# A change to a kernel

A Trainium2 kernel in raw Bass for eight cores. Each change is traced through the code before it is run; then its result is given, and at the end why.

## The inputs

From the reference program:

~~~python
D_MODEL = 1024
BATCH = 16
SEQ = 256
DEPTH = 2
DEC_BATCH = 4
DEC_SEQ = 1024
PAST_LEN = 512
GRID_W = 64
HEAD_DIM = 64
N_Q_HEADS = D_MODEL // 128
N_KV_HEADS = 2
GROUP = N_Q_HEADS // N_KV_HEADS
WINDOW = 128
ATTN_BLOCK = 128
ROPE_THETA = 10000.0
ROPE_AXIS_DIM = HEAD_DIM // 2
LRU_WIDTH = D_MODEL // 2
LRU_BLOCKS = 8
LRU_BLOCK_DIM = LRU_WIDTH // LRU_BLOCKS
LRU_CONV = 4
LRU_C = 8.0
CONF_WIDTH = D_MODEL // 2
CONF_CONV = 31
N_BRANCH = 3
BRANCH_WIDTH = D_MODEL // 2
Q_WIDTH = N_Q_HEADS * HEAD_DIM
KV_WIDTH = N_KV_HEADS * HEAD_DIM
IN_WIDTH = Q_WIDTH + 2 * KV_WIDTH + LRU_WIDTH + 2 * CONF_WIDTH
IN_SPLITS = (Q_WIDTH, Q_WIDTH + KV_WIDTH, Q_WIDTH + 2 * KV_WIDTH, Q_WIDTH + 2 * KV_WIDTH + LRU_WIDTH)
D_FF = 2816
FFN_CONV = 3
N_MOD = 6
ALPHA = (2 * DEPTH) ** 0.25
BETA = (8 * DEPTH) ** -0.25
LN_EPS = 1e-5
NEG_INF = -1e30
def setup_inputs(seed: int = 0) -> dict:
    key = jax.random.key(seed)
    ks = iter(jax.random.split(key, 48))
    f32 = jnp.float32
    def nrm(shape, scale):
        return jax.random.normal(next(ks), shape, f32) * scale
    u = jax.random.uniform(next(ks), (DEPTH, 2, LRU_WIDTH), f32, 0.9, 0.999)
    a_base = u ** (1.0 / LRU_C)
    lru_lambda = jnp.log(a_base) - jnp.log1p(-a_base)
    D = D_MODEL
    return {
        'x_prompt': nrm((BATCH, SEQ, D), 1.0),
        'x_sample': nrm((DEC_BATCH, DEC_SEQ, D), 1.0),
        'cache_k': nrm((DEC_BATCH, DEPTH, PAST_LEN, N_KV_HEADS, HEAD_DIM), 1.0),
        'cache_v': nrm((DEC_BATCH, DEPTH, PAST_LEN, N_KV_HEADS, HEAD_DIM), 1.0),
        'state_lru': nrm((DEC_BATCH, DEPTH, 2, LRU_WIDTH), 0.5),
        'c': nrm((DEC_BATCH, D), 1.0),
        'c_ctx': nrm((D,), 1.0),
        'w_mod': nrm((DEPTH, D, N_MOD * D), 0.5 * D ** -0.5),
        'b_mod': nrm((DEPTH, N_MOD * D), 0.01),
        'w_in': nrm((DEPTH, D, IN_WIDTH), D ** -0.5),
        'attn_sink': nrm((DEPTH, N_Q_HEADS), 1.0),
        'lru_conv_w': nrm((DEPTH, LRU_CONV, LRU_WIDTH), LRU_CONV ** -0.5),
        'lru_conv_b': nrm((DEPTH, LRU_WIDTH), 0.02),
        'lru_wa': nrm((DEPTH, 2, LRU_BLOCKS, LRU_BLOCK_DIM, LRU_BLOCK_DIM), LRU_BLOCK_DIM ** -0.5),
        'lru_ba': nrm((DEPTH, 2, LRU_WIDTH), 0.02),
        'lru_wx': nrm((DEPTH, 2, LRU_BLOCKS, LRU_BLOCK_DIM, LRU_BLOCK_DIM), LRU_BLOCK_DIM ** -0.5),
        'lru_bx': nrm((DEPTH, 2, LRU_WIDTH), 0.02),
        'lru_lambda': lru_lambda,
        'conf_dw_w': nrm((DEPTH, CONF_CONV, CONF_WIDTH), CONF_CONV ** -0.5),
        'conf_dw_b': nrm((DEPTH, CONF_WIDTH), 0.02),
        'conf_ln_g': 1.0 + nrm((DEPTH, CONF_WIDTH), 0.02),
        'conf_ln_b': nrm((DEPTH, CONF_WIDTH), 0.02),
        'w_branch': nrm((DEPTH, N_BRANCH, BRANCH_WIDTH, D), BRANCH_WIDTH ** -0.5),
        'w_merge': nrm((DEPTH, D, N_BRANCH * D), D ** -0.5),
        'b_merge': nrm((DEPTH, N_BRANCH * D), 0.02),
        'w_out': nrm((DEPTH, D, D), BETA * D ** -0.5),
        'ln1_g': 1.0 + nrm((DEPTH, D), 0.02),
        'ln1_b': nrm((DEPTH, D), 0.02),
        'ffn_w_up': nrm((DEPTH, D, 2 * D_FF), D ** -0.5),
        'ffn_conv_w': nrm((DEPTH, FFN_CONV, 2 * D_FF), FFN_CONV ** -0.5),
        'ffn_conv_b': nrm((DEPTH, 2 * D_FF), 0.02),
        'ffn_w_down': nrm((DEPTH, D_FF, D), BETA * D_FF ** -0.5),
        'ln2_g': 1.0 + nrm((DEPTH, D), 0.02),
        'ln2_b': nrm((DEPTH, D), 0.02),
    }
~~~

## The kernel

This version passes the check below. Parts that the changes do not touch are left out, as marked.

~~~python
from contextlib import ExitStack
import numpy as np
import concourse.bass as bass
import concourse.mybir as mybir
from concourse.bass_utils import run_bass_kernel_spmd
F32 = mybir.dt.float32
BF16 = mybir.dt.bfloat16
AF = mybir.ActivationFunctionType
ALU = mybir.AluOpType
D = 1024
T = 1024
DEPTH = 2
NSEG = 4
SEG = 256
# ... lines 15 to 19 left out
NEGM = -30000.0
NSLOT = 4
# ... lines 22 to 27 left out
for _n, _w in [("bmod", 48), ("lcw", 16), ("lcb", 4), ("lba", 8), ("lbx", 8), ("llam", 8), ("cw", 124),
               ("cb", 4), ("clg", 4), ("clb", 4), ("bm", 24), ("l1g", 8), ("l1b", 8), ("fcw", 132),
               ("fcb", 44), ("l2g", 8), ("l2b", 8), ("sink", 8)]:
# ... lines 31 to 40 stand in the diff
        jl = max(4 * th, kb - 1)
        jh = min(4 * th + 3, kb + 1)
# ... lines 43 to 49 stand in the diff
        _m += 128 * (_jh - _jl + 1)
MASK_COLS = _m
class Sig:
# ... lines 53 to 60 left out
class Ins:
    def __init__(self, ins):
        self.ins = ins
    def then_inc(self, sig, event):
        sig.mark(event)
        if self.ins is not None:
            self.ins.then_inc(sig.sem, sig.step)
class Lane:
# ... lines 69 to 71 left out
    def wait_ge(self, sig, event):
        if self.e is None:
            return
        v = sig.value[event]
        if self.seen.get(sig, 0) < v:
            self.e.wait_ge(sig.sem, v)
            self.seen[sig] = v
    def matmul(self, out, lhsT, rhs, start, stop):
        return Ins(self.e and self.e.matmul(out, lhsT, rhs, start=start, stop=stop))
    def transpose(self, out, in_, identity):
        return Ins(self.e and self.e.transpose(out=out, in_=in_, identity=identity))
    def activation(self, out, in_, func, **kw):
        return Ins(self.e and self.e.activation(out=out, in_=in_, func=func, **kw))
    def tensor_tensor(self, out, in0, in1, op):
        return Ins(self.e and self.e.tensor_tensor(out=out, in0=in0, in1=in1, op=op))
    def tensor_scalar(self, out, in0, scalar1, op0, scalar2=0.0, op1=ALU.add):
        return Ins(self.e and self.e.tensor_scalar(out=out, in0=in0, scalar1=scalar1, scalar2=scalar2, op0=op0, op1=op1))
    def scalar_tensor_tensor(self, out, in0, scalar, in1, op0, op1):
        return Ins(self.e and self.e.scalar_tensor_tensor(out=out, in0=in0, scalar=scalar, in1=in1, op0=op0, op1=op1))
    def tensor_tensor_scan(self, out, data0, data1, initial, op0, op1):
# ... lines 92 to 97 stand in the diff
        return Ins(self.e and self.e.memset(ap, value))
    def dma_start(self, out, in_):
        return Ins(self.e and self.e.dma_start(out=out, in_=in_))
class Banks:
    def __init__(self):
        self.of = {}
        self.again()
    def again(self):
        self.held = {}
# ... lines 107 to 112 stand in the diff
        before = self.held.get(b)
        self.held[b] = group
        self.of[group] = b
        return before
def build_program():
# ... lines 118 to 120 left out
        return nc.dram_tensor(name, list(shape), dt, kind="ExternalInput").ap()
    def dout(name, shape, dt=F32):
        return nc.dram_tensor(name, list(shape), dt, kind="ExternalOutput").ap()
    def sb(name, shape, dt):
        return es.enter_context(nc.sbuf_tensor("sb_" + name, list(shape), dt))
# ... lines 126 to 152 left out
    identb = sb("identb", [128, 128], BF16)
# ... lines 154 to 157 left out
    flag = sb("flag", [128, 1], F32)
    ctxb = sb("ctxb", [128, 1], F32)
# ... lines 160 to 163 left out
    ropec = sb("ropec", [128, T], BF16)
    ropes = sb("ropes", [128, T], BF16)
    maskb = sb("maskb", [128, MASK_COLS], BF16)
    lruw = sb("lruw", [128, 16, 128], BF16)
    lrudg = sb("lrudg", [128, 16, 128], BF16)
    esink = sb("esink", [128, 8], F32)
# ... lines 170 to 173 left out
    attnT = sb("attnT", [128, 4, T], BF16)
    lruT = sb("lruT", [128, 4, T], BF16)
    confT = sb("confT", [128, 4, T], BF16)
    xbpad2 = sb("xbpad", [128, 4 * NSEG * XBP], BF16)
    xbpad = xbpad2[:, :].rearrange("p (c s t) -> p c s t", c=4, s=NSEG)
# ... lines 179 to 183 left out
    psum = es.enter_context(nc.psum_tensor("ps", [128, 8, 512], F32))
# ... lines 185 to 192 left out
    def af32(off, shape):
        n = int(np.prod(shape[1:]))
        return shaped(arena[0:shape[0], off // 4:off // 4 + n], shape[1:])
    def abf(off, shape):
        n = int(np.prod(shape[1:]))
        return shaped(arena_b[0:shape[0], off // 2:off // 2 + n], shape[1:])
    def halves(ap):
        return ap.rearrange("p (s t) -> p s t", s=2)
    def segs(ap):
        return ap.rearrange("p (s t) -> p s t", s=NSEG)
    def tsl(th):
        return slice(th * 512, (th + 1) * 512)
    def V(l, name, col=0, n=1):
        o = _VOFF[name] + col
# ... lines 207 to 227 stand in the diff
    Ab = af32(10240, [128, T])
    Sb = af32(14336, [128, T])
    Ib = af32(18432, [128, T])
# ... lines 231 to 262 left out
    wpos = {}
# ... lines 264 to 266 left out
        wpos[name] = len(wtiles)
# ... lines 268 to 272 left out
    def wt_win(l, j):
        c0, nc_ = WIN_TILES[j]
        wt_add(("win", l, j), [((8, nc_), slice(0, 8), slice(0, nc_), rows(win_d[l, :, c0:c0 + nc_]))])
    for l in range(DEPTH):
# ... lines 277 to 287 stand in the diff
                wt_mod(l + 1, j)
        for n in range(8):
            wt_add(("mg", l, n), [((24, 128), slice(b * 8, b * 8 + 8), slice(0, 128),
# ... lines 291 to 300 left out
    w_end = {}
# ... lines 302 to 305 left out
    def sig(name, step=1):
        sigs.append(Sig(es.enter_context(nc.semaphore(name)), step))
        return sigs[-1]
    ld = {n: sig("ld_" + n, 16) for n in ("ident", "vecs", "cond", "flag", "h0", "ropec", "ropes", "mask", "lruw")}
# ... lines 310 to 314 left out
    st_k = sig("st_k", 16)
    st_v = sig("st_v", 16)
    st_h = sig("st_h", 16)
    st_y = [sig("st_y%d" % i, 16) for i in range(8)]
    grp = sig("grp")
    pv_done = sig("pv_done")
    ln_sum = sig("ln_sum")
    by_act = sig("by_act")
    by_dve = sig("by_dve")
# ... lines 324 to 326 left out
    mod_ok = sig("mod_ok")
    h_ok = sig("h_ok")
    lam_act = sig("lam_act")
    lam_dve = sig("lam_dve")
# ... lines 331 to 340 stand in the diff
    lru_dve = sig("lru_dve")
    fin_ok = sig("fin_ok")
# ... lines 343 to 356 left out
    banks = Banks()
    MODB = 7
    def PB(b):
        return psum[:, b, :]
    def PG(group):
        return psum[:, banks.of[group], :]
    def PG2(group):
        b = banks.of[group]
        return psum[:, b:b + 2, :]
    def PGS(group):
        return PG2(group).rearrange("p b (s t) -> p (b s) t", s=2)
# ... lines 368 to 380 stand in the diff
    def pe_bank(pe, group, b):
        before = banks.take(group, b)
        if before in by_act.value:
            pe.wait_ge(by_act, before)
        if before in by_dve.value:
            pe.wait_ge(by_dve, before)
        return PB(b)
    def pe_pair_at(pe, group, b0):
        for b in (b0, b0 + 1):
            before = banks.held.get(b)
            if before in by_act.value:
                pe.wait_ge(by_act, before)
            if before in by_dve.value:
                pe.wait_ge(by_dve, before)
            banks.held[b] = group
        banks.of[group] = b0
        return psum[:, b0:b0 + 2, :]
    def pe_weights(pe, name):
# ... lines 399 to 427 stand in the diff
            ins.then_inc(grp, ("win", l, cname, th))
# ... lines 429 to 506 stand in the diff
                    ins = pe.matmul(ps, lrudg[:, k * 4 + c, :], xbpad[:, c, 2 * th:2 * th + 2, k:k + SEG],
                                    start=(k == 0), stop=(k == 3))
                ins.then_inc(grp, ("lc", l, c, th))
            for d in range(2):
                for gt in range(2):
                    for th in range(2):
                        pe.wait_ge(ld["lruw"], l)
# ... lines 514 to 529 left out
        ps = pe_bank(pe, ("fin", l), banks.turn())
# ... lines 531 to 534 left out
        ps = [pe_bank(pe, ("ln", l, tag, q), banks.turn()) for q in range(4)]
# ... lines 536 to 542 left out
    def pe_merge(pe, l):
        for n in range(8):
            wg = pe_weights(pe, ("mg", l, n))
            for th in range(2):
                for b in range(3):
                    ps = pe_bank(pe, ("G", l, n, th, b), banks.turn())
                    for kc in range(8):
                        ins = pe.matmul(ps, wg[:, b * 8 + kc, :], hT[:, kc, tsl(th)], start=(kc == 0), stop=(kc == 7))
                    ins.then_inc(grp, ("G", l, n, th, b))
# ... lines 552 to 558 stand in the diff
                        pe.wait_ge(conf_ok, (l, 3))
                    ps = pe_bank(pe, ("P", l, n, th, b), banks.turn())
# ... lines 561 to 565 left out
    def pe_sums(pe, l, tag, th, n):
        idx = th * 8 + n
# ... lines 568 to 576 left out
        for idx in range(16 + LN_LAG):
# ... lines 578 to 591 left out
        group = ("up", l, i, hv)
        if th == 0:
            pe_pair_at(pe, group, 4 * (i % 2) + 2 * hv)
        ps = PG2(group)
        co = hv * 256 + (i % 2) * 128
        for kc in range(8):
# ... lines 598 to 603 left out
        for th in range(2):
# ... lines 605 to 611 left out
        banks.i = 0
# ... lines 613 to 618 left out
        group = ("dn", l, n, th)
        if k0 == 0:
            pe_bank(pe, group, (th * 8 + n) % 4)
        for kc in range(k0, k1):
# ... lines 623 to 638 left out
        for idx in range(16 + LN_LAG):
# ... lines 640 to 681 left out
        for th in range(2):
# ... lines 683 to 691 left out
        idx = th * 8 + n
# ... lines 693 to 698 left out
        ps = PG(("ln", l, tag, th, 0))
# ... lines 700 to 707 left out
    def act_h(act, l, tag, th, c):
# ... lines 709 to 715 left out
        act.activation(hT[:, c, tsl(th)], z, AF.Identity, bias=gb[:, part, 1, c:c + 1],
                       scale=gb[:, part, 0, c:c + 1]).then_inc(h_ok, (l if part else l + 1, part, c, th))
    def act_x(act, l, tag, c):
        act.wait_ge(h_ok, (l, 1, c, 1) if tag == "1" else (l + 1, 0, c, 1))
        g, b_ = ("l1g", "l1b") if tag == "1" else ("l2g", "l2b")
        act.activation(xT[:, c, :], xT[:, c, :], AF.Identity, bias=V(l, b_, c, 1), scale=V(l, g, c, 1)).then_inc(xn_ok, (l, tag, c))
# ... lines 722 to 744 left out
    def act_prelude(act, l):
        act.activation(der[:, 40:48], V(l, "llam", 0, 8), AF.Exp, scale=-1.0).then_inc(lam_act, (l, "exp"))
        act.wait_ge(lam_dve, (l, "plus"))
        act.activation(der[:, 32:40], der[:, 40:48], AF.Ln).then_inc(lam_act, (l, "log"))
        act.activation(esink[:], V(l, "sink", 0, 8), AF.Exp).then_inc(sink_ok, l)
        if l == 0:
            act.wait_ge(mod_ok, (0, "A"))
            for th in range(2):
                act.wait_ge(by_dve, ("xt", 4 * th + 3, 1))
                act.wait_ge(by_act, ("xt", 4 * th + 3, 0))
# ... lines 755 to 798 stand in the diff
            for th in range(2):
                group = ("win", l, "g%d" % c, th)
# ... lines 801 to 803 left out
                act.activation(Sb[:, tsl(th)], PG(group), AF.Sigmoid).then_inc(by_act, group)
            for th in range(2):
                act.wait_ge(grp, ("lc", l, c, th))
                act.activation(xl[:, tsl(th)], PG(("lc", l, c, th)), AF.Identity,
                               bias=V(l, "lcb", c, 1)).then_inc(by_act, ("lc", l, c, th))
            for d in range(2):
# ... lines 810 to 813 left out
                for th in range(2):
                    for gt, dst, o in ((0, Rb, 48), (1, Ib, 56)):
                        group = ("gt", l, c, d, gt, th)
                        act.wait_ge(grp, group)
                        act.activation(dst[:, tsl(th)], PG(group), AF.Tanh, bias=der[:, o + d * 4 + c:o + 1 + d * 4 + c],
                                       scale=0.5).then_inc(by_act, group)
# ... lines 820 to 830 left out
    def act_conf(act, l):
        act.wait_ge(lru_ok, (l, 3))
        act_ln(act, l, "c", 4, lambda c: cvo[:, c, :], lambda c: (by_dve, ("cc", l, c, 1)), LN_EPS)
        for c in range(4):
            act.wait_ge(ln_dve, (l, "c", "norm", c))
            act.activation(confT[:, c, :], cvo[:, c, :], AF.Silu, bias=V(l, "clb", c, 1),
                           scale=V(l, "clg", c, 1)).then_inc(conf_ok, (l, c))
    def act_merge(act, l):
        for n in range(8):
            for th in range(2):
                it = n * 2 + th
                for b in range(3):
# ... lines 843 to 845 left out
                    act.activation(sgb[:, it % 2, b, :], PG(("G", l, n, th, b)), AF.Sigmoid,
                                   bias=V(l, "bm", b * 8 + n, 1)).then_inc(by_act, ("G", l, n, th, b))
# ... lines 848 to 889 left out
        dve.tensor_scalar(der[:, 0:8], modT[:, l, 8:16], 1.0, ALU.add).then_inc(mod_ok, (l, "A"))
# ... lines 891 to 896 left out
    def dve_mod_b(dve, l):
# ... lines 898 to 902 left out
        dve.tensor_scalar(der[:, 16:24], modT[:, l, 32:40], 1.0, ALU.add).then_inc(mod_ok, (l, "sc2"))
        dve.wait_ge(mod_ok, (l, "sc2"))
        dve.tensor_tensor(gb[:, 1, 0, :], der[:, 16:24], V(l, "l1g", 0, 8), ALU.mult)
        dve.tensor_tensor(gb[:, 1, 1, :], der[:, 16:24], V(l, "l1b", 0, 8), ALU.mult).then_inc(mod_ok, (l, "bs2"))
        dve.wait_ge(mod_ok, (l, "bs2"))
        dve.tensor_tensor(gb[:, 1, 1, :], gb[:, 1, 1, :], modT[:, l, 24:32], ALU.add).then_inc(mod_ok, (l, "B"))
    def dve_prelude(dve, l):
        dve.wait_ge(lam_act, (l, "exp"))
        dve.tensor_scalar(der[:, 40:48], der[:, 40:48], 1.0, ALU.add).then_inc(lam_dve, (l, "plus"))
# ... lines 912 to 975 stand in the diff
                dve.wait_ge(by_act, ("win", l, "g%d" % c, th))
                dve.tensor_tensor(upad[:, c, 2 * th:2 * th + 2, 15:15 + SEG], halves(PG(group)), halves(Sb[:, tsl(th)]),
                                  ALU.mult).then_inc(by_dve, group)
            dve.wait_ge(by_dve, ("win", l, "a%d" % c, 1))
            dve.tensor_scalar(upad[:, c, 1:4, 0:15], upad[:, c, 0:3, SEG:SEG + 15], flag[:, 0:1], ALU.mult)
            dve.tensor_scalar(upad[:, c, 0:3, SEG + 15:SEG + 30], upad[:, c, 1:4, 15:30], flag[:, 0:1],
                              ALU.mult).then_inc(uh_ok, (l, c))
# ... lines 983 to 985 left out
            for d in range(2):
# ... lines 987 to 998 left out
                for i, s in enumerate(range(NSEG) if d == 0 else range(NSEG - 1, -1, -1)):
                    lo, hi = s * SEG, (s + 1) * SEG
# ... lines 1001 to 1031 left out
        for th in range(2):
# ... lines 1033 to 1072 left out
        r_ = rstd2[:, th, :]
# ... lines 1074 to 1137 left out
        dve.tensor_scalar(ctxb[:], flag[:], -1.0, ALU.add, -NEGM, ALU.mult).then_inc(consts, "ctxb")
# ... lines 1139 to 1158 left out
    def pool_weights(pool, upto):
        while pool.tile <= min(upto, len(wtiles) - 1):
            i = pool.tile
            if i >= NSLOT:
                pool.wait_ge(grp, w_end.get(i - NSLOT))
            for shape, ks, ns, src in wtiles[i]:
                pool.dma_start(slot_view(i % NSLOT, *shape)[:, ks, ns], src).then_inc(w_in[i % NSLOT], i)
            pool.tile = i + 1
    def pool_use(pool, name, ahead=NSLOT - 1):
# ... lines 1168 to 1174 stand in the diff
            ins = pool.tensor_scalar(cdg[:, c % 2, k, :], identb[:], V(l, "cw", k * 4 + c, 1), ALU.mult)
        ins.then_inc(cdg_ok, (l, c))
    def pool_program(pool):
        pool.tile = 0
        pool_weights(pool, NSLOT - 1)
        pool.dma_start(ropec[:], ropec_d).then_inc(ld["ropec"], 0)
        pool.dma_start(ropes[:], ropes_d).then_inc(ld["ropes"], 0)
        pool.dma_start(maskb[:], maskb_d).then_inc(ld["mask"], 0)
# ... lines 1183 to 1185 left out
        pool.wait_ge(ld["vecs"], 0)
        for l in range(DEPTH):
            if l > 0:
                pool.wait_ge(grp, ("fin", l - 1))
# ... lines 1190 to 1204 stand in the diff
            pool.memset(upad[:, :, 3, SEG + 15:SEG + 30], 0.0).then_inc(pads, (l, "u", 1))
            for i in range(16):
                ins = pool.tensor_scalar(lrudg[:, i, :], identb[:], V(l, "lcw", i, 1), ALU.mult)
            ins.then_inc(lrudg_ok, l)
            for g in range(2):
# ... lines 1210 to 1225 stand in the diff
            for j in range(2):
                pool_use(pool, ("out", l, j))
            for c in range(NFF):
# ... lines 1229 to 1238 left out
    def sp_program(sp):
        sp.dma_start(ident[:], ident_d).then_inc(ld["ident"], 0)
        sp.dma_start(vecs[:], vecs_d.rearrange("l p n -> p l n")).then_inc(ld["vecs"], 0)
        sp.dma_start(condt[:], cond_d).then_inc(ld["cond"], 0)
        sp.dma_start(flag[:], flag_d).then_inc(ld["flag"], 0)
        sp.dma_start(h0t[:], h0_d).then_inc(ld["h0"], 0)
        for tb in range(8):
            sp.dma_start(XIN[tb], x_d[tb * 128:(tb + 1) * 128, :]).then_inc(xin_in[tb], 0)
        for l in range(DEPTH):
            sp.wait_ge(h_ok, (l, 0, 7, 1))
# ... lines 1249 to 1257 stand in the diff
        for tb in range(8):
            sp.wait_ge(by_act, ("yt", tb, 0))
            sp.wait_ge(by_dve, ("yt", tb, 1))
            sp.dma_start(y_d[tb * 128:(tb + 1) * 128, :], YT[tb]).then_inc(st_y[tb], 0)
        for l in range(DEPTH):
            sp.wait_ge(st_k, l)
            sp.wait_ge(st_v, l)
            sp.wait_ge(st_h, l)
# ... lines 1266 to 1293 left out
def _rope_tables(active):
    c = np.ones((128, T), np.float32)
    s = np.zeros((128, T), np.float32)
    if active:
# ... lines 1298 to 1301 left out
        for p in range(128):
# ... lines 1303 to 1308 left out
            c[p] = np.cos(ang)
            s[p] = -np.sin(ang) if jj < 16 else np.sin(ang)
# ... lines 1311 to 1318 stand in the diff
            off = MASK_OFF[(th, kb)]
            for j in range(jl, jh + 1):
                q = np.arange(128)[None, :]
                if sample:
                    ok = np.abs((kb * 128 + k) - (j * 128 + q)) <= 128
                else:
# ... lines 1325 to 1336 stand in the diff
    cols = []
# ... lines 1338 to 1357 stand in the diff
            c = int(name[2])
            cols.append(768 + c * 128 + np.arange(128))
# ... lines 1360 to 1365 left out
    cols = np.concatenate(cols)
# ... lines 1367 to 1404 left out
        sh[k] = np.ascontiguousarray(np.asarray(inp[k], np.float32))
    return sh
def make_in_maps(inp):
    sh = _prep_shared(inp)
    xs = np.asarray(inp["x_sample"], np.float32)
    xp = np.asarray(inp["x_prompt"], np.float32)
    ck = np.asarray(inp["cache_k"], np.float32)
# ... lines 1412 to 1420 left out
    for core in range(8):
# ... lines 1422 to 1459 left out
    for core in range(8):
# ... lines 1461 to 1472 left out
~~~

## The check

Each version is built for the chip and then run in the instruction-level simulator with its race detector on. The run must end, and the outputs must be finite and agree with the reference within bounds. A version can fail by a data race, a semaphore race, a deadlock, NaN or inf, wrong values, a read of memory that it has not written, or a refusal by the build. The simulator fills memory that was never written with NaN and refuses most reads of bytes that still belong to an earlier tile.

## Change 1, to the kernel above

~~~diff
--- before.py
+++ after.py
@@ -31,10 +31,11 @@
     _VOFF[_n] = _o
     _o += _w
 NV = _o
-WIN_CHUNKS = ["q0", "qp0", "q1", "qp1", "q2", "qp2", "q3", "qp3", "kA", "kAp", "kB", "kBp",
-              "v", "xb0", "xb1", "xb2", "xb3", "a0", "g0", "a1", "g1", "a2", "g2", "a3", "g3"]
+WIN_CHUNKS = ["kA", "v", "q0", "q1", "q2", "q3", "xb0", "xb1", "xb2", "xb3",
+              "a0", "g0", "a1", "g1", "a2", "g2", "a3", "g3"]
 NWIN = len(WIN_CHUNKS) * 128
-WIN_TILES = [(0, 512), (512, 512), (1024, 512), (1536, 128), (1664, 512), (2176, 512), (2688, 512)]
+WIN_TILES = [(0, 512), (512, 256), (768, 512), (1280, 512), (1792, 512)]
+SWAP16 = list(range(16, 32)) + list(range(16))
 def band_tiles(th):
     out = []
     for kb in range(max(0, 4 * th - 1), min(8, 4 * th + 5)):
@@ -43,7 +44,7 @@
         out.append((kb, jl, jh))
     return out
 MASK_OFF = {}
-_m = 512
+_m = 0
 for _th in range(2):
     for (_kb, _jl, _jh) in band_tiles(_th):
         MASK_OFF[(_th, _kb)] = _m
@@ -92,6 +93,8 @@
         return Ins(self.e and self.e.tensor_tensor_scan(out=out, data0=data0, data1=data1, initial=initial, op0=op0, op1=op1))
     def tensor_copy(self, out, in_):
         return Ins(self.e and self.e.tensor_copy(out=out, in_=in_))
+    def stream_shuffle(self, out, in_, mask):
+        return Ins(self.e and self.e.stream_shuffle(out=out, in_=in_, mask=mask))
     def reciprocal(self, out, in_):
         return Ins(self.e and self.e.reciprocal(out=out, in_=in_))
     def memset(self, ap, value):
@@ -107,6 +110,10 @@
         self.i = 0
     def turn(self):
         b = self.i % 7
+        self.i += 1
+        return b
+    def turn8(self):
+        b = self.i % 8
         self.i += 1
         return b
     def take(self, group, b):
@@ -207,21 +214,22 @@
         return vecs[:, l, o:o + n]
     XIN = [af32(i * 4096, [128, 1024]) for i in range(8)]
     qT = abf(0, [128, 4, T])
-    kz = abf(8192, [128, 4, T])
-    ktok = af32(16384, [128, 8, 128])
-    vtok = af32(20480, [128, 8, 128])
-    vaug = abf(24576, [128, 4, 8, 128])
-    ckf = af32(32768, [128, 4, 128])
-    cksf = af32(34816, [128, 4, 128])
-    ckz = abf(36864, [128, 4, 512])
-    cvaug = abf(40960, [128, 4, 4, 128])
-    NPT = 4
-    vraw = af32(45056, [128, T])
-    pt = abf(45056, [128, NPT, 512])
-    kraw = af32(49152, [128, T])
-    rd = af32(49152, [128, 2, 512])
-    rt1 = af32(53248, [128, 2, 512])
-    rt2 = af32(57344, [128, 2, 512])
+    kT = abf(8192, [128, 2, T])
+    ckT = abf(12288, [128, 2, 512])
+    NPT = 6
+    pt = [abf(16384 + i * 2048, [128, 2, 512]) for i in range(NPT)]
+    kraw = af32(16384, [128, T])
+    vraw = af32(20480, [128, T])
+    vaug = abf(28672, [128, 4, 8, 128])
+    cvaug = abf(36864, [128, 4, 4, 128])
+    ktok = af32(40960, [128, 8, 128])
+    vtok = af32(45056, [128, 8, 128])
+    ckf = af32(49152, [128, 4, 128])
+    cksf = af32(51200, [128, 4, 128])
+    rsh = (af32(14336, [128, 512]), af32(55296, [128, 512]))
+    rt1 = (af32(53248, [128, 512]), af32(57344, [128, 512]))
+    rd = af32(57344, [128, 512])
+    ob = af32(59392, [128, 512])
     xl = af32(0, [128, T])
     xlb = abf(4096, [128, T])
     Rb = af32(6144, [128, T])
@@ -277,11 +285,11 @@
         if l == 0:
             for j in range(4):
                 wt_mod(0, j)
-        for j in range(4):
+        for j in range(3):
             wt_win(l, j)
         for j in range(4, 12):
             wt_mod(l, j)
-        for j in range(4, 7):
+        for j in range(3, 5):
             wt_win(l, j)
         if l + 1 < DEPTH:
             for j in range(4):
@@ -331,10 +339,13 @@
     sink_ok = sig("sink_ok")
     lrudg_ok = sig("lrudg_ok")
     pads = sig("pads")
-    zeros = sig("zeros")
+    ones_ok = sig("ones_ok")
+    vaug_ok = sig("vaug_ok")
+    rope_ok = sig("rope_ok")
     rot_ok = sig("rot_ok")
     rd_ok = sig("rd_ok")
     xbh_ok = sig("xbh_ok")
+    attn_ok = sig("attn_ok")
     uh_ok = sig("uh_ok")
     xlb_ok = sig("xlb_ok")
     lru_act = sig("lru_act")
@@ -368,13 +379,13 @@
     def two(ap):
         return ap.rearrange("p (b t) -> p b t", b=2)
     att_tiles = []
-    for h in range(8):
+    for c in range(4):
         for th in range(2):
             tl = [("ctx", kc, 0, 0) for kc in range(4)] + [("band",) + bt for bt in band_tiles(th)]
             for ti, t_ in enumerate(tl):
-                att_tiles.append((h, th, ti, len(tl), t_))
+                att_tiles.append((c, th, ti, len(tl), t_))
     NT = len(att_tiles)
-    LAG = 3
+    LAG = 5
     LN_LAG = 3
     Z_AT = {"1": (0, 0, 0, 2, 1, 2, 1, 2), "2": (0, 0, 0, 2, 3, 3, 0, 0)}
     YT_AT = {14: (0, 1), 15: (2, 3)}
@@ -399,29 +410,29 @@
         i = wpos[name]
         pe.wait_ge(w_in[i % NSLOT], i)
         return wview(name)
-    def pe_mod(pe, l, j):
+    def pe_mod(pe, l, j, n4s=range(4)):
         wv = pe_weights(pe, ("mod", l, j))
         pe.wait_ge(scond_ok, 0)
-        if j == 0 and l > 0:
-            pe.wait_ge(mod_ok, (l - 1, "B"))
-            pe_bank(pe, ("mod", l, j), MODB)
-        elif j == 4:
-            pe.wait_ge(mod_ok, (l, "A"))
+        if n4s[0] == 0 and j == 0:
+            pe_bank(pe, ("mod", l, "A"), MODB)
+        elif n4s[0] == 0 and j == 4:
+            pe_bank(pe, ("mod", l, "B"), MODB)
         ps = PB(MODB)
-        for n4 in range(4):
+        for n4 in n4s:
             col = j * 4 + n4
             for kc in range(8):
                 ins = pe.matmul(ps[:, col:col + 1], wv[:, kc, n4 * 128:(n4 + 1) * 128], scond[:, kc:kc + 1],
                                 start=(kc == 0), stop=(kc == 7))
-        ins.then_inc(grp, ("mod", l, j))
-        w_end[wpos[("mod", l, j)]] = ("mod", l, j)
-    def pe_win(pe, l, cname, ths=(0, 1)):
+        if n4s[-1] == 3:
+            ins.then_inc(grp, ("mod", l, j))
+            w_end[wpos[("mod", l, j)]] = ("mod", l, j)
+    def pe_win(pe, l, cname, ths=(0, 1), turn=banks.turn):
         col = WIN_CHUNKS.index(cname) * 128
         j = [i for i, (c0, n_) in enumerate(WIN_TILES) if c0 <= col < c0 + n_][0]
         off = col - WIN_TILES[j][0]
         wv = pe_weights(pe, ("win", l, j))
         for th in ths:
-            ps = pe_bank(pe, ("win", l, cname, th), banks.turn())
+            ps = pe_bank(pe, ("win", l, cname, th), turn())
             for kc in range(8):
                 pe.wait_ge(h_ok, (l, 0, kc, th))
                 ins = pe.matmul(ps, wv[:, kc, off:off + 128], hT[:, kc, tsl(th)], start=(kc == 0), stop=(kc == 7))
@@ -429,78 +440,78 @@
         w_end[wpos[("win", l, j)]] = ("win", l, cname, 1)
     def pe_attn_in(pe, l):
         for th in range(2):
-            for cname in WIN_CHUNKS[:13]:
-                pe_win(pe, l, cname, (th,))
+            for cname in WIN_CHUNKS[:10]:
+                pe_win(pe, l, cname, (th,), banks.turn8)
         for name, raw in (("k", kraw), ("v", vraw)):
             for th in range(2):
                 pe.wait_ge(by_act, ("win", l, "kA" if name == "k" else "v", th))
-                ps = pe_bank(pe, ("tok", l, name, th), banks.turn())
+                ps = pe_bank(pe, ("tok", l, name, th), banks.turn8())
                 for q in range(4):
                     blk = th * 4 + q
                     ins = pe.transpose(ps[:, q * 128:(q + 1) * 128], raw[:, blk * 128:(blk + 1) * 128], ident[:])
                 ins.then_inc(grp, ("tok", l, name, th))
         for vi, (sig_, src) in enumerate(((ck_in, ckf), (cks_in, cksf))):
             pe.wait_ge(sig_, l)
-            ps = pe_bank(pe, ("ck", l, vi), banks.turn())
+            ps = pe_bank(pe, ("ck", l, vi), banks.turn8())
             for kc in range(4):
                 ins = pe.transpose(ps[:, kc * 128:(kc + 1) * 128], src[:, kc, :], ident[:])
             ins.then_inc(grp, ("ck", l, vi))
     def pe_scores(pe, l, gi):
-        h, th, ti, ntl, (kind, kb, jl, jh) = att_tiles[gi]
-        c, g, e_ = h // 2, h // 4, h % 2
+        c, th, ti, ntl, (kind, kb, jl, jh) = att_tiles[gi]
+        g = c // 2
         pe.wait_ge(rot_ok, (l, "q%d" % c, th))
-        ps = pe_bank(pe, ("S", l, gi), gi % 4)
+        ps = pe_pair_at(pe, ("S", l, gi), 2 * (gi % 2))
+        ver = [0 if e_ == g else 1 for e_ in range(2)]
+        own = [slice(64 * e_, 64 * e_ + 64) for e_ in range(2)]
         if kind == "ctx":
-            pe.wait_ge(zeros, (l, 1, 1))
             pe.wait_ge(by_act, ("ck", l, 1))
-            ins = pe.matmul(ps, ckz[:, g * 2 + e_, kb * 128:(kb + 1) * 128], qT[:, c, tsl(th)], start=True, stop=True)
+            for e_ in range(2):
+                ins = pe.matmul(ps[:, e_, :], ckT[own[e_], ver[e_], kb * 128:(kb + 1) * 128], qT[own[e_], c, tsl(th)],
+                                start=True, stop=True)
         else:
-            pe.wait_ge(zeros, (l, 0, 1))
-            pe.wait_ge(rot_ok, (l, "kB", 1))
+            pe.wait_ge(rot_ok, (l, "kA", 1))
+            pe.wait_ge(ld["mask"], 0)
             n = (jh - jl + 1) * 128
             mo = MASK_OFF[(th, kb)]
-            pe.wait_ge(ld["mask"], 0)
-            pe.matmul(ps[:, 0:n], kz[:, g * 2 + e_, kb * 128:(kb + 1) * 128], qT[:, c, jl * 128:(jh + 1) * 128],
-                      start=True, stop=False)
-            ins = pe.matmul(ps[:, 0:n], identb[:], maskb[:, mo:mo + n], start=False, stop=True)
+            for e_ in range(2):
+                pe.matmul(ps[:, e_, 0:n], kT[own[e_], ver[e_], kb * 128:(kb + 1) * 128], qT[own[e_], c, jl * 128:(jh + 1) * 128],
+                          start=True, stop=False)
+            for e_ in range(2):
+                ins = pe.matmul(ps[:, e_, 0:n], identb[:], maskb[:, mo:mo + n], start=False, stop=True)
         ins.then_inc(grp, ("S", l, gi))
     def pe_values(pe, l, gi):
-        h, th, ti, ntl, (kind, kb, jl, jh) = att_tiles[gi]
-        e_, g = h % 2, h // 4
-        if ti == 0:
-            pe_bank(pe, ("O", l, h, th), 4 + (h * 2 + th) % 2)
-        ps = PG(("O", l, h, th))
+        c, th, ti, ntl, (kind, kb, jl, jh) = att_tiles[gi]
+        g = c // 2
         if kind == "ctx":
-            pe.wait_ge(zeros, (l, 3, 1))
+            pe.wait_ge(ones_ok, (l, "ctx", 1))
             pe.wait_ge(cv_in, l)
-            vv, q0, q1 = cvaug[:, g * 2 + e_, kb, :], 0, 512
+            q0, q1 = 0, 512
         else:
-            pe.wait_ge(zeros, (l, 2, 1))
-            pe.wait_ge(by_dve, ("tok", l, "v", 1))
-            pe.wait_ge(by_act, ("tok", l, "v", 1))
-            vv, q0, q1 = vaug[:, g * 2 + e_, kb, :], jl * 128 - th * 512, (jh + 1) * 128 - th * 512
+            pe.wait_ge(vaug_ok, (l, 1))
+            q0, q1 = jl * 128 - th * 512, (jh + 1) * 128 - th * 512
         pe.wait_ge(by_act, ("S", l, gi))
-        ins = pe.matmul(ps[:, q0:q1], vv, pt[:, gi % NPT, 0:q1 - q0], start=(ti == 0), stop=(ti == ntl - 1))
-        ins.then_inc(pv_done, (l, gi))
+        for e_ in range(2):
+            group = ("O", l, c, th, e_)
+            if ti == 0:
+                pe_bank(pe, group, 4 + (2 * (c * 2 + th) + e_) % 3)
+            vv = cvaug[:, g * 2 + e_, kb, :] if kind == "ctx" else vaug[:, g * 2 + e_, kb, :]
+            ins = pe.matmul(PG(group)[:, q0:q1], vv, pt[gi % NPT][:, e_, 0:q1 - q0], start=(ti == 0), stop=(ti == ntl - 1))
+            ins.then_inc(pv_done, (l, gi, e_))
     def pe_attn(pe, l):
-        modj = 4
         for gi in range(NT + LAG):
             if gi < NT:
                 pe_scores(pe, l, gi)
-                h, th, ti = att_tiles[gi][:3]
-                if ti == 0 and th == 1 and modj < 12:
-                    pe_mod(pe, l, modj)
-                    modj += 1
+                c, th, ti = att_tiles[gi][:3]
+                if ti % 2 == 1:
+                    pe_mod(pe, l, 4 + 2 * c + th, (ti // 2,))
             if gi >= LAG:
                 pe_values(pe, l, gi - LAG)
     def pe_lru(pe, l):
         for c in range(4):
-            pe_win(pe, l, "xb%d" % c)
-        for c in range(4):
             pe_win(pe, l, "a%d" % c)
             pe_win(pe, l, "g%d" % c)
             for th in range(2):
-                pe.wait_ge(xbh_ok, (l, c))
+                pe.wait_ge(xbh_ok, l)
                 pe.wait_ge(pads, (l, "xb", 1)); pe.wait_ge(lrudg_ok, l)
                 ps = pe_bank(pe, ("lc", l, c, th), banks.turn())
                 for k in range(4):
@@ -552,7 +563,7 @@
                 wb = pe_weights(pe, ("br", l, n))
                 for b, src in ((0, attnT), (1, lruT), (2, confT)):
                     if b == 0:
-                        pe.wait_ge(by_dve, ("O", l, 7, 1))
+                        pe.wait_ge(attn_ok, (l, 3, 1))
                     elif b == 1:
                         pe.wait_ge(lru_ok, (l, 3))
                     else:
@@ -755,44 +766,43 @@
                 for c in range(8):
                     act.activation(hT[:, c, tsl(th)], xT[:, c, tsl(th)], AF.Identity, bias=modT[:, 0, c:c + 1],
                                    scale=der[:, c:c + 1]).then_inc(h_ok, (0, 0, c, th))
-        else:
-            for c in range(8):
-                act_x(act, l - 1, "2", c)
+    def act_attn_in(act, l, th):
+        act.wait_ge(grp, ("win", l, "kA", th))
+        act.activation(kraw[:, tsl(th)], PG(("win", l, "kA", th)), AF.Copy).then_inc(by_act, ("win", l, "kA", th))
+        act.wait_ge(grp, ("win", l, "v", th))
+        act.activation(vraw[:, tsl(th)], PG(("win", l, "v", th)), AF.Copy).then_inc(by_act, ("win", l, "v", th))
+        for c in range(4):
+            group = ("win", l, "xb%d" % c, th)
+            act.wait_ge(grp, group)
+            act.activation(xbpad[:, c, 2 * th:2 * th + 2, 2:2 + SEG], halves(PG(group)), AF.Copy).then_inc(by_act, group)
     def act_attn(act, l):
         for th in range(2):
-            act.wait_ge(grp, ("win", l, "kA", th))
-            act.wait_ge(by_dve, ("win", l, "kA", th))
-            act.activation(kraw[:, tsl(th)], PG(("win", l, "kA", th)), AF.Copy).then_inc(by_act, ("win", l, "kA", th))
-            act.wait_ge(grp, ("win", l, "v", th))
-            act.activation(vraw[:, tsl(th)], PG(("win", l, "v", th)), AF.Copy).then_inc(by_act, ("win", l, "v", th))
-        for th in range(2):
-            act.wait_ge(by_dve, ("tok", l, "v", th))
-            for g in range(2):
-                src = PG(("tok", l, "v", th)).rearrange("p (q t) -> p q t", q=4)[:, :, g * 64:(g + 1) * 64]
-                act.activation(vaug[:, g * 2, th * 4:(th + 1) * 4, 0:64], src, AF.Copy).then_inc(by_act, ("tok", l, "v", th))
-        for vi, (lo, hi) in enumerate(((0, 3), (2, 1))):
+            act_attn_in(act, l, th)
+        for name, tok in (("k", ktok), ("v", vtok)):
+            for th in range(2):
+                group = ("tok", l, name, th)
+                act.wait_ge(grp, group)
+                act.activation(tok[:, th * 4:(th + 1) * 4, :], PG(group).rearrange("p (q t) -> p q t", q=4),
+                               AF.Copy).then_inc(by_act, group)
+        for vi in range(2):
             act.wait_ge(grp, ("ck", l, vi))
-            ps = PG(("ck", l, vi))
-            act.activation(ckz[0:64, lo, :], ps[0:64, :], AF.Copy).then_inc(by_act, ("ck", l, vi))
-            act.activation(ckz[64:128, hi, :], ps[64:128, :], AF.Copy).then_inc(by_act, ("ck", l, vi))
+            act.activation(ckT[:, vi, :], PG(("ck", l, vi)), AF.Copy).then_inc(by_act, ("ck", l, vi))
         for gi in range(NT):
             kind, kb, jl, jh = att_tiles[gi][4]
             act.wait_ge(grp, ("S", l, gi))
             if gi >= NPT:
-                act.wait_ge(pv_done, (l, gi - NPT))
-            ps = PG(("S", l, gi))
+                act.wait_ge(pv_done, (l, gi - NPT, 1))
+            ps = PG2(("S", l, gi))
             if kind == "ctx":
                 act.wait_ge(consts, "ctxb")
-                act.activation(pt[:, gi % NPT, :], ps, AF.Exp, scale=0.125, bias=ctxb[:, 0:1]).then_inc(by_act, ("S", l, gi))
+                act.activation(pt[gi % NPT], ps, AF.Exp, scale=0.125, bias=ctxb[:, 0:1]).then_inc(by_act, ("S", l, gi))
             else:
                 n = (jh - jl + 1) * 128
-                act.activation(pt[:, gi % NPT, 0:n], ps[:, 0:n], AF.Exp, scale=0.125).then_inc(by_act, ("S", l, gi))
+                act.activation(pt[gi % NPT][:, :, 0:n], ps[:, :, 0:n], AF.Exp, scale=0.125).then_inc(by_act, ("S", l, gi))
     def act_lru(act, l):
-        for c in range(4):
-            for th in range(2):
-                group = ("win", l, "xb%d" % c, th)
-                act.wait_ge(grp, group)
-                act.activation(xbpad[:, c, 2 * th:2 * th + 2, 2:2 + SEG], halves(PG(group)), AF.Copy).then_inc(by_act, group)
+        if l > 0:
+            for c in range(8):
+                act_x(act, l - 1, "2", c)
         act.wait_ge(st_k, l)
         act.wait_ge(st_v, l)
         for c in range(4):
@@ -912,64 +922,61 @@
         dve.wait_ge(lam_act, (l, "log"))
         dve.tensor_scalar(der[:, 32:40], der[:, 32:40], -4.0, ALU.mult).then_inc(lam_dve, (l, "lam"))
         dve.tensor_scalar(der[:, 48:64], V(l, "lba", 0, 16), 0.5, ALU.mult).then_inc(lam_dve, (l, "half"))
-    def dve_rope(dve, l, base, th, before):
-        g0, g1 = ("win", l, base, th), ("win", l, base[0] + "p" + base[1] if base[0] == "q" else base + "p", th)
-        t1, t2 = rt1[:, th, :], rt2[:, th, :]
-        if before is not None:
-            dve.wait_ge(rot_ok, (l, before, th))
-        dve.wait_ge(grp, g0)
-        dve.tensor_tensor(t1, PG(g0), ropec[:, tsl(th)], ALU.mult).then_inc(by_dve, g0)
-        dve.wait_ge(grp, g1)
-        dve.tensor_tensor(t2, PG(g1), ropes[:, tsl(th)], ALU.mult).then_inc(by_dve, g1)
-        dve.wait_ge(by_dve, g1)
-        if base[0] == "q":
-            dve.tensor_tensor(qT[:, int(base[1]), tsl(th)], t1, t2, ALU.add).then_inc(rot_ok, (l, base, th))
+    def dve_rope(dve, l, name, th):
+        group = ("win", l, name, th)
+        t1, sh = rt1[th], rsh[th]
+        if name == "kA":
+            src = kraw[:, tsl(th)]
+            dve.wait_ge(by_act, group)
         else:
-            lo, hi = (0, 3) if base == "kA" else (2, 1)
-            dve.tensor_tensor(kz[0:64, lo, tsl(th)], t1[0:64, :], t2[0:64, :], ALU.add)
-            dve.tensor_tensor(kz[64:128, hi, tsl(th)], t1[64:128, :], t2[64:128, :], ALU.add).then_inc(rot_ok, (l, base, th))
+            src = PG(group)
+            dve.wait_ge(grp, group)
+        dve.stream_shuffle(sh, src, SWAP16).then_inc(rope_ok, (l, name, th, "shuffle"))
+        dve.tensor_tensor(t1, src, ropec[:, tsl(th)], ALU.mult).then_inc(by_dve, group)
+        dve.wait_ge(rope_ok, (l, name, th, "shuffle"))
+        dve.tensor_tensor(sh, sh, ropes[:, tsl(th)], ALU.mult).then_inc(rope_ok, (l, name, th, "sin"))
+        dve.wait_ge(by_dve, group)
+        dve.wait_ge(rope_ok, (l, name, th, "sin"))
+        if name == "kA":
+            dve.tensor_tensor(kT[0:64, 1, tsl(th)], t1[64:128, :], sh[64:128, :], ALU.add)
+            dve.tensor_tensor(kT[64:128, 1, tsl(th)], t1[0:64, :], sh[0:64, :], ALU.add)
+            dve.tensor_tensor(kT[:, 0, tsl(th)], t1, sh, ALU.add).then_inc(rot_ok, (l, name, th))
+        else:
+            dve.tensor_tensor(qT[:, int(name[1]), tsl(th)], t1, sh, ALU.add).then_inc(rot_ok, (l, name, th))
+        dve.wait_ge(rot_ok, (l, name, th))
     def dve_attn(dve, l):
         dve.wait_ge(ld["ropec"], 0)
         dve.wait_ge(ld["ropes"], 0)
         for th in range(2):
-            before = None
-            for base in ("q0", "q1", "q2", "q3", "kA", "kB"):
-                dve_rope(dve, l, base, th, before)
-                before = base
-        for name, tok in (("k", ktok), ("v", vtok)):
-            for th in range(2):
-                group = ("tok", l, name, th)
-                dve.wait_ge(grp, group)
-                src = PG(group).rearrange("p (q t) -> p q t", q=4)
-                dve.tensor_copy(tok[:, th * 4:(th + 1) * 4, :], src).then_inc(by_dve, group)
-                if name == "v":
-                    for g in range(2):
-                        dve.tensor_copy(vaug[:, g * 2 + 1, th * 4:(th + 1) * 4, 64:128],
-                                        src[:, :, g * 64:(g + 1) * 64]).then_inc(by_dve, group)
+            for name in ("kA", "q0", "q1", "q2", "q3"):
+                dve_rope(dve, l, name, th)
+        dve.wait_ge(ld["flag"], 0)
+        dve.wait_ge(by_act, ("win", l, "xb3", 1))
+        dve.tensor_scalar(xbpad[:, :, 1:4, 0:2], xbpad[:, :, 0:3, SEG:SEG + 2], flag[:, 0:1], ALU.mult)
+        dve.tensor_scalar(xbpad[:, :, 0:3, SEG + 2:SEG + 3], xbpad[:, :, 1:4, 2:3], flag[:, 0:1], ALU.mult).then_inc(xbh_ok, l)
         gi = -1
-        for h in range(8):
+        for c in range(4):
             for th in range(2):
                 gi += 4 + len(band_tiles(th))
-                c, e_, par = h // 2, h % 2, (h * 2 + th) % 2
-                own = slice(e_ * 64, e_ * 64 + 64)
-                oth = slice(64 - e_ * 64, 128 - e_ * 64)
-                r_ = rd[own, par, :]
-                ps = PG(("O", l, h, th))
-                dve.wait_ge(pv_done, (l, gi))
                 dve.wait_ge(sink_ok, l)
-                dve.tensor_scalar(r_, ps[oth, :], esink[own, h:h + 1], ALU.add).then_inc(rd_ok, (l, h, th, 0))
-                dve.wait_ge(rd_ok, (l, h, th, 0))
-                dve.reciprocal(r_, r_).then_inc(rd_ok, (l, h, th, 1))
-                dve.wait_ge(rd_ok, (l, h, th, 1))
-                dve.tensor_tensor(attnT[own, c, tsl(th)], ps[own, :], r_, ALU.mult).then_inc(by_dve, ("O", l, h, th))
+                if (c, th) != (0, 0):
+                    dve.wait_ge(attn_ok, (l, c if th else c - 1, 1 - th))
+                for e_ in range(2):
+                    group = ("O", l, c, th, e_)
+                    own = slice(e_ * 64, e_ * 64 + 64)
+                    oth = slice(64 - e_ * 64, 128 - e_ * 64)
+                    ps = PG(group)
+                    dve.wait_ge(pv_done, (l, gi, e_))
+                    dve.tensor_scalar(rd[own, :], ps[oth, :], esink[own, 2 * c + e_:2 * c + e_ + 1], ALU.add).then_inc(rd_ok, (l, c, th, e_))
+                    dve.tensor_copy(ob[own, :], ps[own, :]).then_inc(by_dve, group)
+                dve.wait_ge(rd_ok, (l, c, th, 1))
+                dve.reciprocal(rd, rd).then_inc(rd_ok, (l, c, th, 2))
+                dve.wait_ge(rd_ok, (l, c, th, 2))
+                dve.wait_ge(by_dve, ("O", l, c, th, 1))
+                dve.tensor_tensor(attnT[:, c, tsl(th)], ob, rd, ALU.mult).then_inc(attn_ok, (l, c, th))
     def dve_lru(dve, l):
         dve.wait_ge(ld["flag"], 0)
         dve.wait_ge(ld["h0"], 0)
-        for c in range(4):
-            dve.wait_ge(by_act, ("win", l, "xb%d" % c, 1))
-            dve.tensor_scalar(xbpad[:, c, 1:4, 0:2], xbpad[:, c, 0:3, SEG:SEG + 2], flag[:, 0:1], ALU.mult)
-            dve.tensor_scalar(xbpad[:, c, 0:3, SEG + 2:SEG + 3], xbpad[:, c, 1:4, 2:3], flag[:, 0:1],
-                              ALU.mult).then_inc(xbh_ok, (l, c))
         for c in range(4):
             for th in range(2):
                 group = ("win", l, "a%d" % c, th)
@@ -1168,7 +1175,9 @@
         pool_weights(pool, wpos[name] + ahead)
     def pool_cdg(pool, l, c):
         if c < 2:
-            pool.wait_ge(pv_done, (l, NT - 1))
+            pool.wait_ge(pv_done, (l, NT - 1, 1))
+            pool.wait_ge(st_k, l)
+            pool.wait_ge(st_v, l)
         else:
             pool.wait_ge(grp, ("cc", l, c - 2, 1))
         for k in range(31):
@@ -1190,15 +1199,9 @@
             pool.dma_start(lruw[:], lruw_d[l]).then_inc(ld["lruw"], l)
             pool.wait_ge(h_ok, (l, 0, 7, 1))
             for e_ in range(2):
-                pool.memset(kz[64 * e_:64 * e_ + 64, 1 - e_::2, :], 0.0).then_inc(zeros, (l, 0, e_))
-                pool.wait_ge(zeros, (l, 0, e_))
+                pool.memset(cvaug[:, e_::2, :, 64 - 64 * e_:128 - 64 * e_], 1.0).then_inc(ones_ok, (l, "ctx", e_))
             for e_ in range(2):
-                pool.memset(ckz[64 * e_:64 * e_ + 64, 1 - e_::2, :], 0.0).then_inc(zeros, (l, 1, e_))
-                pool.wait_ge(zeros, (l, 1, e_))
-            for e_ in range(2):
-                pool.memset(cvaug[:, e_::2, :, 64 - 64 * e_:128 - 64 * e_], 1.0).then_inc(zeros, (l, 3, e_))
-            for e_ in range(2):
-                pool.memset(vaug[:, e_::2, :, 64 - 64 * e_:128 - 64 * e_], 1.0).then_inc(zeros, (l, 2, e_))
+                pool.memset(vaug[:, e_::2, :, 64 - 64 * e_:128 - 64 * e_], 1.0).then_inc(ones_ok, (l, "band", e_))
             pool.memset(xbpad[:, :, 0, 0:2], 0.0).then_inc(pads, (l, "xb", 0))
             pool.memset(xbpad[:, :, 3, SEG + 2:SEG + 3], 0.0).then_inc(pads, (l, "xb", 1))
             pool.memset(upad[:, :, 0, 0:15], 0.0).then_inc(pads, (l, "u", 0))
@@ -1210,16 +1213,23 @@
                 for e_ in range(2):
                     pool.dma_start(cvaug[:, g * 2 + e_, :, e_ * 64:(e_ + 1) * 64],
                                    cv_d[l][:, g * 64:(g + 1) * 64].rearrange("(k p) n -> p k n", p=128)).then_inc(cv_in, l)
-            for j in range(4):
+            for j in range(3):
                 pool_use(pool, ("win", l, j))
-            for j in range(4, 12):
+            pool_use(pool, ("mod", l, 4))
+            for th in range(2):
+                pool.wait_ge(by_act, ("tok", l, "v", th))
+                for g in range(2):
+                    for e_ in range(2):
+                        ins = pool.tensor_copy(vaug[:, g * 2 + e_, th * 4:(th + 1) * 4, e_ * 64:(e_ + 1) * 64],
+                                               vtok[:, th * 4:(th + 1) * 4, g * 64:(g + 1) * 64])
+                ins.then_inc(vaug_ok, (l, th))
+            for j in range(5, 12):
                 pool_use(pool, ("mod", l, j))
             pool_cdg(pool, l, 0)
             pool_cdg(pool, l, 1)
-            for j in range(4, 7):
+            for j in range(3, 5):
                 pool_use(pool, ("win", l, j))
-                if j >= 5:
-                    pool_cdg(pool, l, j - 3)
+                pool_cdg(pool, l, j - 1)
             for n in range(8):
                 pool_use(pool, ("mg", l, n))
                 pool_use(pool, ("br", l, n), NSLOT - 2)
@@ -1249,9 +1259,9 @@
             sp.dma_start(ckf, ck_d[l].rearrange("(k p) n -> p k n", p=128)).then_inc(ck_in, l)
             sp.dma_start(cksf[:, :, 0:64], ck_d[l][:, 64:128].rearrange("(k p) n -> p k n", p=128)).then_inc(cks_in, l)
             sp.dma_start(cksf[:, :, 64:128], ck_d[l][:, 0:64].rearrange("(k p) n -> p k n", p=128)).then_inc(cks_in, l)
-            sp.wait_ge(by_dve, ("tok", l, "k", 1))
+            sp.wait_ge(by_act, ("tok", l, "k", 1))
             sp.dma_start(nk_d[l].rearrange("(b p) n -> p b n", p=128), ktok).then_inc(st_k, l)
-            sp.wait_ge(by_dve, ("tok", l, "v", 1))
+            sp.wait_ge(by_act, ("tok", l, "v", 1))
             sp.dma_start(nv_d[l].rearrange("(b p) n -> p b n", p=128), vtok).then_inc(st_v, l)
             sp.wait_ge(by_act, ("fin", l))
             sp.dma_start(nh_d[l], fint[:, :]).then_inc(st_h, l)
@@ -1311,8 +1321,6 @@
     return c, s
 def _mask_table(sample):
     m = np.zeros((128, MASK_COLS), np.float32)
-    if not sample:
-        m[:, 0:512] = NEGM
     k = np.arange(128)[:, None]
     for th in range(2):
         for (kb, jl, jh) in band_tiles(th):
@@ -1325,12 +1333,6 @@
                     ok = np.broadcast_to(np.array(kb // 2 == j // 2), (128, 128))
                 m[:, off + (j - jl) * 128: off + (j - jl + 1) * 128] = np.where(ok, 0.0, NEGM)
     return m
-def _partner(cols64):
-    cols64 = np.asarray(cols64)
-    idx = np.arange(64)
-    j = idx % 32
-    p = np.where(j < 16, idx + 16, idx - 16)
-    return cols64[p]
 def _prep_shared(inp):
     sh = {}
     w_in = np.asarray(inp["w_in"], np.float32)
@@ -1338,20 +1340,11 @@
     qc = lambda h: np.arange(h * 64, (h + 1) * 64)
     kc = lambda g: 512 + np.arange(g * 64, (g + 1) * 64)
     for name in WIN_CHUNKS:
-        if name.startswith("qp"):
-            c = int(name[2])
-            cols.append(np.concatenate([_partner(qc(2 * c)), _partner(qc(2 * c + 1))]))
-        elif name.startswith("q"):
+        if name.startswith("q"):
             c = int(name[1])
             cols.append(np.concatenate([qc(2 * c), qc(2 * c + 1)]))
         elif name == "kA":
             cols.append(np.concatenate([kc(0), kc(1)]))
-        elif name == "kB":
-            cols.append(np.concatenate([kc(1), kc(0)]))
-        elif name == "kAp":
-            cols.append(np.concatenate([_partner(kc(0)), _partner(kc(1))]))
-        elif name == "kBp":
-            cols.append(np.concatenate([_partner(kc(1)), _partner(kc(0))]))
         elif name == "v":
             cols.append(640 + np.arange(128))
         elif name.startswith("xb"):
~~~

### Trace

1. The hunks in order.
- Host column order: `WIN_CHUNKS` loses the partner chunks and `kB`; `WIN_TILES` becomes five tiles; mask offsets start at 0.
- New `stream_shuffle` wrapper and `turn8`, which adds bank 7 to the rotation.
- Arena remap: `kT`, `ckT`, six `pt` slots, `rsh`, `rt1`, `rd`, `ob`.
- New signals `ones_ok`, `vaug_ok`, `rope_ok`, `attn_ok`; `zeros` goes.
- Attention handles head pairs; `LAG` 5.
- `pe_mod` is split by `n4s`, with new bank keys.
- Rope uses a shuffle; `xb` moves before attention; `act_x` moves into `act_lru`.
- Pool fills `vaug`; `cdg` gains `st_k`, `st_v` waits; SP waits on `by_act`.

2. Arena bytes:
- `qT` 0–8192, `kT` to 12288, `ckT` to 14336, `rsh[0]` to 16384.
- `pt` 16384–28672, over `kraw` (16384–20480) and `vraw` (20480–24576).
- `vaug` to 36864, `cvaug` to 40960, `ktok` to 45056, `vtok` to 49152, `ckf` to 51200, `cksf` to 53248.
- `rt1[0]` to 55296, `rsh[1]` to 57344, `rt1[1]` and `rd` 57344–59392, `ob` to 61440.

The old top was also 61440. The live overlaps are `pt` on `kraw`/`vraw`, and `rd` on `rt1[1]`. For the second, every rope ends in `dve.wait_ge(rot_ok, (l, name, th))` before the engine reaches `rd`.

3. Can exp 1 write `pt[1]` (18432–20480) while DVE still reads `kraw` for `kA`, th 1? The ctx score waits only for `rot_ok` of `q0`, th 0, and for `by_act` of `ck`. The rotation adds the order. Per layer, turns 0–9 are th 0, turns 10–19 are th 1 (kA 10, v 11, q0 12, q1 13, q2 14, q3 15), and turns 20–25 are tok and ck. Turn 20 reuses the bank of turn 12, so the first tok transpose waits for `by_dve` of `q0`, th 1. DVE reaches that rope only after waiting `rot_ok` of `kA`, th 1. The eight-turn distance holds for any starting index. The PE transposes of `kraw` and `vraw` precede the scores on PE, whose matmuls complete in program order per the Trainium skill's TensorE page.

4. Rope values. `SWAP16` exchanges 16-row halves within each 32, the pairing `_partner` encoded; the printed `-np.sin if jj < 16` keeps the sign. The Trainium skill's VectorE page lists STREAM_SHUFFLE with a PSUM operand at 1×, so a PSUM source is a listed form. The shuffle's `sh` is waited through `rope_ok` before the multiply, and `t1` and `sh` before the add. Both SBUF inputs of `kT[0:64, 1]` start at partition 64, so they share a quadrant. Two unsignalled `kT` writes precede the signalled one on the FIFO DVE queue. Releasing a q bank on `by_dve` of the `t1` product also covers the earlier shuffle on that queue.

5. Head mapping. `ver` is 0 when `e_ == g`. For g=0, e=1, `kT[64:128, 1]` holds rows 0–63 of kA, which is kv head 0. For g=1, e=0, `kT[0:64, 1]` holds kv head 1. `ckT` version 1 comes from `cksf`, whose halves SP swaps. `lhsT` and `rhs` both start at 0 or 64. The two 64-row matmuls go to separate banks `ps[:, 0]` and `ps[:, 1]`, so the different-row-tile collision is avoided. The mask matmul then spans all rows and follows both.

6. Loop counts. `band_tiles(0)` gives kb 0–4 and `band_tiles(1)` gives kb 3–7, so each pass has 9 tiles and NT is 72. Odd ti 1, 3, 5, 7 gives n4 0–3; `4 + 2 * c + th` runs 4 to 11. Every mod tile is completed once. Slots: exp gi waits `pv_done` of gi−6, and PE has issued values up to gi−6 before scores gi; S banks at gi=0, 1, 2 are 0–1, 2–3, 0–1. At gi=71 the same distances hold, and no cycle appears.

7. O banks `4 + (...) % 3`: pass 0 uses 4, 5; pass 1 uses 6, 4; pass 7 uses 6, 4. Each reuse goes through `pe_bank`, waiting for the `ob` copy, which follows the denominator read on DVE. `attn_ok` serialises `rd` and `ob`: (c=0, th=1) waits (0, 0), and (1, 0) waits (0, 1). Bank 7 is left to mod.

8. Bank 7. Could win overwrite mod A before DVE reads it? The first win matmul waits `h_ok`, and for layer 0 ACT waited `mod_ok` "A"; the layer-1 source of that order is left out. At mod 4 the bank holds a turn8 group marked in `by_act` or `by_dve`, and `pe_bank` waits for it. The dropped `mod_ok (l - 1, "B")` wait now depends on whether ("mod", l, "B") is marked in `by_dve`, or on an indirect order. The lines of `dve_mod_b` that read PSUM and the call site of mod (1, 0) are left out, so this stays open.

9. Pool and weights. Tiles win 0–2 fit in 4 slots for both th passes. `pool_use(mod 4)` loads mod 7, needing only win 2 released by `xb3`, before attention; then `vaug` copies follow `by_act` of tok v. The first band values need `vaug_ok`, which depends on no attention step. mod 8 needs mod 4, finished at gi=7. `cdg` 2 now follows win 3 with two tiles past win 4 already loaded, the same lead as before.

10. `vaug` columns: memset `64-64*e_` and copy `e_*64` are disjoint, and each core copies its own partitions; the last copy signals. Ones precede it on the Pool queue, which PE's `vaug_ok` wait relies on; the Trainium skill's PSUM page calls GpSimd strict FIFO, while its GPSIMD page warns about cores reading each other's output, which does not occur here. `cvaug` uses an explicit `ones_ok`, then `cv_in`.

11. `xbpad`: ACT writes 2:2+SEG, Pool memsets only outer pads, and DVE waits for `by_act` of `xb3`, th 1, the last of eight ACT copies. The conv matmul waits `xbh_ok`, `pads` and `lrudg_ok`. `act_x` waits on its `h_ok` and stays ahead of merge on ACT. `cdg`'s byte offset is left out; its new `st_k` wait covers an overlap with `ktok`.

12. Weighing. The riskiest new access is exp writing `pt` over `kraw`; it closes at the bank wait on `by_dve` of `q0`, th 1, behind `dve.wait_ge(rot_ok, (l, name, th))`. The mod B release, the layer-1 order of step 8 and the `cdg` offset rest on unprinted lines. No printed line shows a fault, so the forecast is a pass, with a PSUM race on bank 7 as the residual risk.

Verdict before the run: it passes the check (chance of passing: 75 in 100).

### Result

The version passed the check. It also gave the right result on a Trainium2 chip.

## Why change 1 passed

A near version failed with a data race:

~~~text
PsumBankConflict: PSUM bank conflict (core 0): DVE READ(ps) and the earlier Activation READ(ps) both use PSUM bank 0, partitions 0-31, and nothing orders them: the earlier instruction is Activation instruction #30 and engine DVE is only synchronized with Activation instructions through #21.
Prior Instruction I-7748 : ACT Activation out=[dt.float32@sb_arena_set+4096:[[15360, 128], [1, 512]]] in=[dt.float32@ps_set:[[4096, 128], [1, 512]], 0, 1, 0] func=ActivationFunctionType.Copy  update:S[by_act]++1
[cut]
~~~

From that version to this one:

~~~diff
--- before.py
+++ after.py
@@ -926,7 +926,12 @@
         group = ("win", l, name, th)
         t1, sh = rt1[th], rsh[th]
-        dve.wait_ge(grp, group)
-        dve.stream_shuffle(sh, PG(group), SWAP16).then_inc(rope_ok, (l, name, th, "shuffle"))
-        dve.tensor_tensor(t1, PG(group), ropec[:, tsl(th)], ALU.mult).then_inc(by_dve, group)
+        if name == "kA":
+            src = kraw[:, tsl(th)]
+            dve.wait_ge(by_act, group)
+        else:
+            src = PG(group)
+            dve.wait_ge(grp, group)
+        dve.stream_shuffle(sh, src, SWAP16).then_inc(rope_ok, (l, name, th, "shuffle"))
+        dve.tensor_tensor(t1, src, ropec[:, tsl(th)], ALU.mult).then_inc(by_dve, group)
         dve.wait_ge(rope_ok, (l, name, th, "shuffle"))
         dve.tensor_tensor(sh, sh, ropes[:, tsl(th)], ALU.mult).then_inc(rope_ok, (l, name, th, "sin"))
@@ -1172,4 +1177,6 @@
         if c < 2:
             pool.wait_ge(pv_done, (l, NT - 1, 1))
+            pool.wait_ge(st_k, l)
+            pool.wait_ge(st_v, l)
         else:
             pool.wait_ge(grp, ("cc", l, c - 2, 1))
~~~

The easiest break is the `kA` bank. The Activation engine copies it into `kraw`, and the rope also needs the same values. The old kernel ordered the two readers with `act.wait_ge(by_dve, ("win", l, "kA", th))`, which the change removes.

In this version the Vector engine no longer reads that bank. For `kA`, `src = kraw[:, tsl(th)]` follows `dve.wait_ge(by_act, group)`, so the shuffle and the cosine product read SBUF after the copy. Query banks have one reader, Vector; `v` and `xb` banks have one, Activation.

The near version used `PG(group)` for every name behind only `dve.wait_ge(grp, group)`. Its message names an Activation Copy to arena offset 4096. That is 4096 fp32 words, or 16384 bytes, where `kraw` begins: the th 0 half, read from bank 0, the bank of the first turn. On the Vector engine the near version's `kA` shuffle and cosine product read that bank behind `grp` alone, and these are the two reads that the first hunk moves to `kraw`. The part of the message shown does not say which of the two was caught.

The rule comes from the message, and the Trainium skill's PSUM page agrees: two engines on one bank and quadrant collide, reads against reads included.

The other hunk makes `pool_cdg` wait for `st_k` and `st_v`. The message does not speak of it, and the `cdg` offset is not printed.

The trace in hindsight. The forecast was right. The recounted arena offsets, the turns 12 and 20 on one bank, the 72 tiles, the O banks 4, 5, 6 and the `pv_done` distance of six all hold.

The trace never asked whether two engines read the `kA` bank, the place where the near version failed. Step 4 follows only a q bank's release, and the last step put the residual risk on bank 7.

Step 8 (the mod B release, the layer-1 order) and the `cdg` offset in step 11 rested on left-out lines. The simulator's pass settles both for its race detector, and the chip's right result shows that no harm appeared there.

To carry over. When a change drops a wait between two engines that read one PSUM bank, list every reader of that bank and find what orders them, since two reads collide as well; here one reader was moved to the SBUF copy behind the copy's own semaphore.
